# A change to a kernel

A Trainium2 kernel in Tile for eight cores. Each change is traced through the code before it is run; then its result is given, and at the end why.

## The inputs

From the reference program:

~~~python
D_MODEL = 1024
BATCH = 1
SEQ = 512
DEPTH = 2
HEAD_DIM = 64
N_HEADS = D_MODEL // HEAD_DIM
A_GROUPS = ((128, 1), (512, 4), (2048, 16))
A_HEADS_PER_GROUP = N_HEADS // 4
A_HEADS = A_HEADS_PER_GROUP * len(A_GROUPS)
B_HEADS = N_HEADS - A_HEADS
GRID_W = 64
NA_ROWS_MAX = 8
NA_COLS = 16
NA_QCOLS = 16
T5_BUCKETS = 32
T5_MAX_DIST = 1024
CONV_WIDTH = 31
N_EXPERTS = 16
N_GROUPS = 4
TOP_K = 2
D_EXPERT = 512
ALPHA = (2 * DEPTH) ** 0.25
BETA = (8 * DEPTH) ** -0.25
LN_EPS = 1e-5
NEG = -1e30
kernel_name = "hybrid_dilated_natten_conformer_moe_encoder"
_drawn_inputs = setup_float32
def setup_float32(seed: int = 0) -> dict:
    key = jax.random.key(0)
    ks = jax.random.split(key, 24)
    f32 = jnp.float32
    d = D_MODEL
    n_even = (DEPTH + 1) // 2
    n_odd = DEPTH // 2
    def nrm(k, shape, scale):
        return jax.random.normal(k, shape, f32) * scale
    return {
        'x': nrm(ks[0], (BATCH, SEQ, d), 1.0),
        'w_in_attn': nrm(ks[1], (n_even, d, 3 * d), d ** -0.5),
        'w_out_attn': nrm(ks[2], (n_even, d, d), d ** -0.5 * BETA),
        'rel_bias': nrm(ks[3], (T5_BUCKETS, A_HEADS), 0.2),
        'rpb_2d': nrm(ks[4], (n_even, B_HEADS, 2 * NA_ROWS_MAX - 1, 2 * NA_COLS - 1), 0.2),
        'w_pw1': nrm(ks[5], (n_odd, d, 2 * d), d ** -0.5),
        'b_pw1': nrm(ks[6], (n_odd, 2 * d), 0.02),
        'w_dw': nrm(ks[7], (n_odd, CONV_WIDTH, d), CONV_WIDTH ** -0.5),
        'b_dw': nrm(ks[8], (n_odd, d), 0.02),
        'conv_ln_g': 1.0 + nrm(ks[9], (n_odd, d), 0.05),
        'conv_ln_b': nrm(ks[10], (n_odd, d), 0.02),
        'w_pw2': nrm(ks[11], (n_odd, d, d), d ** -0.5 * BETA),
        'b_pw2': nrm(ks[12], (n_odd, d), 0.02),
        'ln_mix_g': 1.0 + nrm(ks[13], (DEPTH, d), 0.05),
        'ln_mix_b': nrm(ks[14], (DEPTH, d), 0.02),
        'ln_ffn_g': 1.0 + nrm(ks[15], (DEPTH, d), 0.05),
        'ln_ffn_b': nrm(ks[16], (DEPTH, d), 0.02),
        'w_router': nrm(ks[17], (d, N_EXPERTS), d ** -0.5),
        'router_bias': nrm(ks[18], (N_EXPERTS,), 0.01),
        'w_gate': nrm(ks[19], (DEPTH, N_EXPERTS, d, D_EXPERT), d ** -0.5),
        'w_up': nrm(ks[20], (DEPTH, N_EXPERTS, d, D_EXPERT), d ** -0.5),
        'w_down': nrm(ks[21], (DEPTH, N_EXPERTS, D_EXPERT, d), D_EXPERT ** -0.5 * BETA),
    }
def setup_float32(seed=0):
    import zlib
    import numpy as np
    out = dict(_drawn_inputs(seed))
    spreads = {}
    factors = {'rel_bias': 3.398,
     'rpb_2d': 3.16,
     'b_pw1': 8.0,
     'b_dw': 3.338,
     'conv_ln_b': 3.807,
     'b_pw2': 3.007,
     'conv_ln_g': 2.758}
    for name, (base, spread) in spreads.items():
        noise = np.random.default_rng([zlib.crc32(name.encode()), seed]).standard_normal(out[name].shape)
        drawn = base * np.exp(spread * noise) if base else spread * noise
        out[name] = __import__('jax').numpy.asarray(drawn.astype(out[name].dtype))
    for name, factor in factors.items():
        out[name] = (out[name] * factor).astype(out[name].dtype)
    return out
def setup_inputs():
    return {k: jnp.asarray(v).astype(jnp.bfloat16) for k, v in setup_float32(0).items()}
~~~

## The kernel

This version passes the check below.

~~~python
import math
from contextlib import ExitStack
import ml_dtypes
import numpy as np
import concourse.bass as bass
from concourse import mybir
BF = mybir.dt.bfloat16
F32 = mybir.dt.float32
U32 = mybir.dt.uint32
I32 = mybir.dt.int32
E_ = mybir.EngineType
ENGINES = (E_.PE, E_.DVE, E_.Activation)
A = mybir.AluOpType
F = mybir.ActivationFunctionType
AX = mybir.AxisListType
GROUP = [list(range(8))]
S, D, H = 512, 1024, 512
ALPHA = 4 ** 0.25
EPS = 1e-5
NEG = -1e30
CAP = 128
TAPS = 31
def input_shard_spec():
    e = ("core_a", "core_b", "hbm")
    return {
        "w_gate": (None, e, None, None),
        "w_up": (None, e, None, None),
        "w_down": (None, e, None, None),
        "w_dw": (None, None, e),
        "b_dw": (None, e),
    }
def _bucket_onehot():
    rel = np.arange(1024) - 511
    n = np.abs(rel)
    nf = np.maximum(n, 1).astype(np.float32)
    large = 8 + (np.log(nf / np.float32(8)) / np.float32(math.log(1024 / 8)) * np.float32(8)).astype(np.int32)
    large = np.minimum(large, 15)
    b = np.where(rel > 0, 16, 0) + np.where(n < 8, n, large)
    return (np.arange(32)[:, None] == b[None, :]).astype(np.float32)
def _masks():
    d = np.arange(896)[None, :] + np.arange(128)[:, None] - 511
    out = []
    for dil in (1, 4, 16):
        out.append((d % dil == 0) & (np.abs(d) <= 64 * dil))
    w0 = np.clip((127 - np.arange(128)) % 64 - 8, 0, 48)[:, None]
    k = np.arange(896)[None, :] % 64
    out.append((k >= w0) & (k < w0 + 16))
    return np.where(np.stack(out), 0.0, NEG)
def kernel(tc, ins, outs):
    with tc.manual_schedule():
        with ExitStack() as es:
            _kernel(tc, ins, outs, es)
def _kernel(tc, ins, outs, es):
    nc = tc.nc
    bf16 = ml_dtypes.bfloat16
    PE, DV, AC, PL = nc.tensor, nc.vector, nc.scalar, nc.gpsimd
    idx = np.arange(128)
    eye = np.eye(128, dtype=np.float32)
    anti = eye[::-1]
    ahi = float(np.float32(ALPHA).astype(bf16))
    alo = float(np.float32(ALPHA - ahi).astype(bf16))
    dup = (idx[None, :] % 64 == np.arange(128)[:, None]).astype(np.float32)
    tri = (np.arange(128)[:, None] < (idx[None, :] % 64)).astype(np.float32) - 1024.0 * dup
    iota = np.tile(np.arange(CAP, dtype=np.float32)[None, :], (128, 1))
    cb_np = np.concatenate([eye, anti, ahi * eye, alo * eye, tri, np.ones((128, 128), np.float32), iota], 1)
    cb_d = nc.inline_tensor(cb_np.astype(bf16), name="c_bf")
    pairm = 0.5 * ((idx[:, None] % 64) == (idx[None, :] % 64)).astype(np.float32)
    cf_np = np.concatenate([pairm, eye, np.ones((128, 128)), np.full((128, 16), -0.5), np.tile([[0.0, EPS, 0.0, 0.0]], (128, 4)),
                            pairm * np.where(idx < 64, 1.0, -1.0)[:, None]], 1).astype(np.float32)
    cf_d = nc.inline_tensor(np.ascontiguousarray(cf_np), name="c_f32")
    onehot_d = nc.inline_tensor(_bucket_onehot().astype(bf16), name="c_onehot")
    masks_d = nc.inline_tensor(_masks().astype(bf16), name="c_masks")
    pid = nc.sync.partition_id()
    vpid = nc.vector.partition_id()
    snap = nc.sync.snap
    wp = es.enter_context(tc.sbuf_pool(name="wp", bufs=1))
    sp = es.enter_context(tc.sbuf_pool(name="sp", bufs=1))
    ap2 = es.enter_context(tc.sbuf_pool(name="ap2", bufs=3))
    dp = es.enter_context(tc.tile_pool(name="dp", bufs=1, space=bass.MemoryType.DRAM))
    pp = es.enter_context(tc.psum_pool(name="pp", bufs=8))
    dma = nc.sync.dma_start
    def ps(name, dt=F32):
        return pp.tile([128, 512] if dt == F32 else [128, 1024], dt, name=name, tag="b")
    def after(ins_, *on):
        for o in on:
            tc.add_manual_dep(ins_.ins, o.ins.name, mybir.DependencyInfo(mybir.DependencyClass.Sync, mybir.DependencyReason.DATA), reason="load order")
    class Exchange:
        def __init__(self, *bufs):
            self.cm = tc.collective(replica_groups=GROUP, shared_outs=list(bufs), sems=len(bufs))
            self.cc = self.cm.__enter__()
            self.bufs, self.n = bufs, 0
        def send(self, in_ap, out_ap=None, **kw):
            sem, full = self.cc.sems[self.n], self.bufs[self.n]
            self.n += 1
            inc = self.cc.remote_dma_broadcast_einops(full if out_ap is None else out_ap, in_ap, remote_sem=sem, **kw)
            self.cc.wait_inc(sem, inc, acquire=[full])
            if self.n == len(self.bufs):
                self.cm.__exit__(None, None, None)
    def T(shape, name, dt=F32, tag=None):
        return sp.tile(shape, dt, name=name, **({"tag": tag} if tag else {}))
    x = ins["x"]
    cb = wp.tile([128, 768 + CAP], BF, name="cb")
    cf = wp.tile([128, 544], F32, name="cf")
    ident, anti_, ahi_, alo_, trim, ones = (cb[:, i * 128:i * 128 + 128] for i in range(6))
    iota_ = cb[:, 768:768 + CAP]
    pairm_, eyef, onef, nhalf, epsf = cf[:, 0:128], cf[:, 128:256], cf[:, 256:384], cf[:, 384:400], cf[:, 400:416]
    difm_ = cf[:, 416:544]
    relb = wp.tile([32, 16], BF, name="relb")
    warm_in = wp.tile([128, 512], BF, name="warm_in")
    DV.memset(warm_in[:], 0.0)
    DV.memset(relb[:], 0.0)
    def warm(n):
        p = ps(f"warm{len(warmed)}")
        warmed.append(n)
        for _ in range(n):
            PE.matmul(p[:], warm_in[:, 0:128], warm_in[:], start=True, stop=True)
    warmed = []
    oneh = T([32, 1024], "oneh", BF, "xe")
    tv = dp.tile([16, 1024], BF, name="tv")
    dma(tv[12:16, :].rearrange("h (a b) -> (h a) b", b=128), warm_in[0:32, 0:128])
    dma(relb[:, 0:12], ins["rel_bias"][:, :])
    dma(oneh[:], onehot_d[:])
    dma(cb[:], cb_d[:])
    xt_tok = T([128, 4, D], "xt_tok", BF, "xg")
    xv = x[0, :, :].rearrange("(t p) d -> p t d", p=128)
    for t in range(4):
        dma(xt_tok[:, t, :], xv[:, t, :])
    dma(tv[12:16, 48:48 + 960].rearrange("h (i s) -> h i s", s=64)[:, :, 0:31], ins["rpb_2d"][0, :, :, :])
    tvs = T([16, 1024], "tvs", BF, "yd")
    warm(7)
    for i in range(2):
        p = ps(f"tvp{i}")
        PE.matmul(p[0:16, :], relb[:], oneh[:, i * 512:i * 512 + 512], start=True, stop=True)
        DV.tensor_copy(tvs[:, i * 512:i * 512 + 512], p[0:16, :])
    win = wp.tile([128, 8, 3, 128], BF, name="win", tag="win")
    isb = snap((pid + 2) // 8)
    offs = (pid * 128 + isb * 1536, pid * 128 + isb * 1024 + 768, pid * 128 + isb * 512 + 1536)
    wi = ins["w_in_attn"]
    def load_win(n):
        dma(win[:, :, n, :], wi[0, :, bass.ds(snap(offs[n]), 128)].rearrange("(k p) c -> p k c", p=128))
    load_win(2)
    dma(tv[0:12, :], tvs[0:12, :])
    load_win(0)
    load_win(1)
    mask = T([128, 896], "mask", BF, "P")
    dma(mask[:], masks_d[bass.ds(snap(pid // 2), 1), :, :].rearrange("o p k -> (o p) k"))
    bw = T([128, 2, 896], "bw", BF, "ysend")
    for hh in range(2):
        row = tv[bass.ds(snap(pid * 2 + hh), 1), :]
        src = bass.AP(row.tensor, row.offset, [[1, 128], [1, 896]])
        dma(bw[:, hh, :], src)
    dma(cf[:], cf_d[:])
    wdw = wp.tile([32, 128], BF, name="wdw")
    DV.memset(wdw[:], 0.0)
    dma(wdw[0:TAPS, :], ins["w_dw"][0, :, :])
    x_own = sp.tile([128, 512], BF, name="x_own")
    xo = x[0, :, :].rearrange("(t s a) (h c) -> s h t a c", t=4, s=8, h=2)
    for h in range(2):
        dma(x_own[h * 64:h * 64 + 64, :], xo[bass.ds(pid, 1), h, :, :, :].rearrange("o t a c -> (o t) a c"))
    wout = wp.tile([128, 8, D], BF, name="wout", tag="w16")
    wov = ins["w_out_attn"][0, :, :].rearrange("(k p) d -> p k d", p=128)
    for i in range(4):
        dma(wout[:, 2 * i:2 * i + 2, :], wov[:, 2 * i:2 * i + 2, :])
    def bc_half(ap1d, name, tag=None):
        t = wp.tile([128, 512], BF, name=name, tag=tag or name)
        for h in range(2):
            dma(t[h * 64:h * 64 + 64, :], ap1d[:, h * 512:h * 512 + 512].broadcast_to([64, 512]))
        return t
    lng, lnb = [None] * 4, [None] * 4
    def load_ln(i):
        key = "ln_ffn" if i % 2 else "ln_mix"
        lng[i] = bc_half(ins[key + "_g"][i // 2:i // 2 + 1, :], f"lg{i}", f"lg{i % 2}")
        lnb[i] = bc_half(ins[key + "_b"][i // 2:i // 2 + 1, :], f"lb{i}", f"lb{i % 2}")
    load_ln(0)
    wr = wp.tile([128, 8, 16], BF, name="wr")
    dma(wr[:], ins["w_router"][:, :].rearrange("(k p) e -> p k e", p=128))
    lcol = wp.tile([128, 2, 2, 8], BF, name="lcol")
    for l in range(2):
        for i, key in enumerate(("ln_mix_g", "ln_mix_b")):
            dma(lcol[:, l, i, :], ins[key][l, :].rearrange("(r c) -> c r", c=128))
    rbias = wp.tile([64, 16], BF, name="rbias")
    dma(rbias[:], ins["router_bias"][:].rearrange("(o e) -> o e", o=1).broadcast_to([64, 16]))
    W = {}
    def moe_tile(l, key):
        kk, n = (4, 1024) if key == "w_down" else (8, 512)
        W[key, l] = wp.tile([128, 2, kk, n], BF, name=f"{key}{l}", tag=f"{key}{l}")
    def load_moe(l, key, e, part, gate=()):
        t = W[key, l]
        kk = t.shape[2] // 2
        ks = slice(part * kk, part * kk + kk)
        d_ = dma(t[:, e, ks, :], ins[key][l, e, :, :].rearrange("(k p) n -> p k n", p=128)[:, ks, :])
        after(d_, *gate)
    for key in ("w_gate", "w_up", "w_down"):
        moe_tile(0, key)
    xT = wp.tile([128, 8, S], BF, name="xT", tag="w_down1")
    vx = sp.tile([128, 4, 2, 65], BF, name="vx")
    DV.memset(vx[:], 1.0)
    def trans_x(t):
        p = ps(f"xTp{t}", BF)
        for k in range(8):
            PE.transpose(p[:, k * 128:k * 128 + 128], xt_tok[:, t, k * 128:k * 128 + 128], ident)
        (DV.tensor_copy if t % 2 else AC.copy)(xT[:, :, t * 128:t * 128 + 128], p[:].rearrange("p (k c) -> p k c", k=8))
    def vproj(t):
        p = ps(f"v{t}")
        for k in range(8):
            PE.matmul(p[:, 0:128], xT[:, k, t * 128:t * 128 + 128], win[:, k, 2, :], start=(k == 0), stop=(k == 7))
        DV.tensor_copy(vx[:, t, :, 0:64], p[:, 0:128].rearrange("p (h c) -> p h c", h=2))
    for t in range(4):
        trans_x(t)
    for t in range(4):
        vproj(t)
    for c0, c1 in ((384, 896), (0, 384)):
        DV.tensor_tensor(bw[:, :, c0:c1], bw[:, :, c0:c1], mask[:, c0:c1].unsqueeze(1).broadcast_to([128, 2, c1 - c0]), op=A.add)
    qT = sp.tile([128, S], BF, name="qT")
    kT = sp.tile([128, S], BF, name="kT")
    for n, dst in ((0, qT), (1, kT)):
        p = ps(f"qk{n}")
        for k in range(8):
            PE.matmul(p[:], win[:, k, n, :], xT[:, k, :], start=(k == 0), stop=(k == 7))
        if n == 0:
            AC.mul(dst[:], p[:], 0.125)
        else:
            AC.copy(dst[:], p[:])
    warm(3)
    pw = ps("pwt", BF)
    PE.transpose(pw[:, 0:32], wdw[:], ident[0:32, 0:32])
    wdt = sp.tile([128, 32], BF, name="wdt")
    DV.tensor_copy(wdt[:], pw[:, 0:32])
    diag = wp.tile([128, TAPS, 128], BF, name="diag")
    for k in range(0, TAPS, 4):
        n = min(4, TAPS - k)
        PL.tensor_tensor(diag[:, k:k + n, :], ident.unsqueeze(1).broadcast_to([128, n, 128]),
                         wdt[:, k:k + n].unsqueeze(2).broadcast_to([128, n, 128]), op=A.mult)
    osend = sp.tile([128, 4, 136], BF, name="osend")
    orecv = T([64, 8, 136], "orecv", BF)
    ex = Exchange(orecv[:].bitcast(U32))
    prs, poss = {}, {}
    last_exp = {}
    def att_s(i):
        t, hh = divmod(i, 2)
        st = osend[:, t, 128:136].bitcast(F32)
        p = ps(f"s{i}")
        hs = slice(hh * 64, hh * 64 + 64)
        PE.matmul(p[:], anti_, bw[:, hh, 384 - 128 * t:896 - 128 * t], start=True, stop=False)
        PE.matmul(p[:], qT[hs, t * 128:t * 128 + 128], kT[hs, :], start=False, stop=True)
        nm = st[:, 2 + hh:3 + hh]
        DV.tensor_reduce(nm, p[:], axis=AX.X, op=A.max, negate=True)
        pr = ap2.tile([128, 512], BF, name="pr")
        last_exp[i] = AC.activation(pr[:], p[:], F.Exp, bias=nm, scale=1.0)
        prs[i] = pr
    def att_t(i):
        pT = ps(f"pT{i}", BF)
        for kt in range(4):
            PE.transpose(pT[:, kt * 128:kt * 128 + 128], prs[i][:, kt * 128:kt * 128 + 128], ident)
        pts = ap2.tile([128, 4, 128], BF, name="pts")
        (DV.tensor_copy if i % 2 else AC.copy)(pts[:], pT[:, 0:512].rearrange("p (k q) -> p k q", k=4))
        prs[i] = pts
    def att_o(i):
        t, hh = divmod(i, 2)
        if hh == 0:
            poss[t] = ps(f"o{t}")
        po = poss[t]
        for kt in range(4):
            PE.matmul(po[:, hh * 65:hh * 65 + 65], prs[i][:, kt, :], vx[:, kt, hh, :], start=(kt == 0), stop=(kt == 3))
        if hh == 1:
            pv = po[:, 0:130].rearrange("p (h c) -> p h c", h=2)
            DV.tensor_copy(osend[:, t, 0:128].rearrange("p (h c) -> p h c", h=2), pv[:, :, 0:64])
            DV.tensor_copy(osend[:, t, 128:136].bitcast(F32)[:, 0:2], pv[:, :, 64])
    for i in range(8 + 3):
        if i < 8:
            att_s(i)
        if 0 <= i - 2 < 8:
            att_t(i - 2)
        if i - 3 >= 0:
            att_o(i - 3)
    ex.send(osend[:].bitcast(U32), rearrange="R (S a) t f -> S (t a) R f", sizes={"a": 16})
    wrg = wp.tile([128, 2, 8, 16], F32, name="wrg")
    rsum = wp.tile([64, 2, 2, 16], F32, name="rsum")
    prs_ = ps("rsump")
    warm(8)
    for l in range(2):
        PL.tensor_tensor(wrg[:, l], wr[:], lcol[:, l, 0, :].unsqueeze(2).broadcast_to([128, 8, 16]), op=A.mult)
        for i in range(2):
            c0 = (2 * l + i) * 16
            for k in range(8):
                PE.matmul(prs_[0:64, c0:c0 + 16], lcol[:, l, i, k:k + 1].broadcast_to([128, 64]), wr[:, k, :], start=(k == 0), stop=(k == 7))
    AC.copy(rsum[:].rearrange("p l i e -> p (l i e)"), prs_[0:64, 0:64])
    for l in range(2):
        DV.tensor_scalar(rsum[:, l, 0, :], rsum[:, l, 0, :], -1.0, None, op0=A.mult)
    stt = orecv[:, :, 128:136].bitcast(F32)
    nmv = stt[:, 0:6, 2:4].rearrange("p (g r) h -> p g r h", g=3)
    sv = stt[:, 0:6, 0:2].rearrange("p (g r) h -> p g r h", g=3)
    mn = sp.tile([64, 2, 2], F32, name="mn")
    wt = sp.tile([64, 16], F32, name="wt")
    ee = sp.tile([64, 3, 2, 2], F32, name="ee")
    comb0 = DV.tensor_tensor(mn[:], nmv[:, 0], nmv[:, 1], op=A.min)
    DV.reciprocal(wt[:, 12:16].rearrange("p (r h) -> p r h", r=2), stt[:, 6:8, 0:2])
    DV.tensor_tensor(mn[:], mn[:], nmv[:, 2], op=A.min)
    for g in range(3):
        DV.tensor_tensor(ee[:, g], mn[:], nmv[:, g], op=A.subtract)
    AC.activation(ee[:], ee[:], F.Exp)
    es_ = sp.tile([64, 3, 2, 2], F32, name="es_")
    DV.tensor_tensor(es_[:], ee[:], sv, op=A.mult)
    den = sp.tile([64, 2, 2], F32, name="den")
    DV.tensor_reduce(den[:].rearrange("p r h -> p (r h)"), es_[:].rearrange("p g r h -> p (r h) g"), axis=AX.X, op=A.add)
    DV.reciprocal(den[:], den[:])
    DV.tensor_tensor(wt[:, 0:12].rearrange("p (g r) -> p g r", g=3), ee[:].rearrange("p g r h -> p g (r h)"),
                     den[:].rearrange("p r h -> p (r h)").unsqueeze(1).broadcast_to([64, 3, 4]), op=A.mult)
    oc = T([64, 16, 64], "oc", BF, "PT")
    ov = orecv[:, :, 0:128].rearrange("p r (h c) -> p r h c", h=2)
    wv_ = wt[:].rearrange("p (r h) -> p r h", h=2)
    oT = sp.tile([128, 8, 64], BF, name="oT")
    pT = ps("oTp", BF)
    mproj = [ps(f"mproj{q}")[:, 0:256] for q in range(2)]
    for q in range(2):
        PE.matmul(mproj[q], ahi_, x_own[:, q * 256:q * 256 + 256], start=True, stop=False)
        PE.matmul(mproj[q], alo_, x_own[:, q * 256:q * 256 + 256], start=False, stop=False)
    warm(6)
    for i in range(2):
        rs = slice(4 * i, 4 * i + 4)
        DV.tensor_tensor(oc[:, 8 * i:8 * i + 8, :].rearrange("p (r h) c -> p r h c", h=2), ov[:, rs],
                         wv_[:, rs].unsqueeze(3).broadcast_to([64, 4, 2, 64]), op=A.mult)
        for r in range(4 * i, 4 * i + 4):
            PE.transpose(pT[:, r * 64:r * 64 + 64], oc[:, 2 * r:2 * r + 2, :].rearrange("p h c -> p (h c)"), ident[0:64, 0:64])
        AC.copy(oT[:, rs, :], pT[:, 256 * i:256 * i + 256].rearrange("p (r c) -> p r c", r=4))
    def col_pair(out_t, lhs, rhs, q, stop):
        for h in range(2):
            c0 = h * 512 + q * 256
            PE.matmul(out_t[h * 64:h * 64 + 64, :], lhs, rhs[:, c0:c0 + 256], start=False, stop=stop)
    for q in range(2):
        for r in range(8):
            col_pair(mproj[q], oT[:, r, :], wout[:, r, :], q, r == 7)
    for key in ("w_gate", "w_up"):
        for part in range(2):
            load_moe(0, key, 0, part, (comb0,))
    for key in ("w_gate", "w_up"):
        for part in range(2):
            load_moe(0, key, 1, part, (comb0,))
    load_ln(1)
    def ln_stats(y, i):
        st = T([128, 2, 6], f"bs{i}")
        for q in range(2):
            DV.bn_stats(st[:, q, :], y[q])
        mv = T([128, 2], f"mv{i}")
        DV.bn_aggr(mv[:], st[:].rearrange("p j s -> p (j s)"))
        return mv
    def ln_eps(i):
        p = ps(f"lnp{i}")
        PE.matmul(p[:, 0:3], pairm_, epsf[:, 0:3], start=True, stop=False)
        return p
    def ln_rstd(p, mv, i):
        PE.matmul(p[:, 0:2], pairm_, mv[:], start=False, stop=False)
        PE.matmul(p[:, 2:3], difm_, mv[:, 0:1], start=False, stop=True)
        ve = T([128, 2], f"ve{i}")
        rstd = T([128, 1], f"rstd{i}")
        DV.tensor_copy(ve[:], p[:, 1:3])
        DV.scalar_tensor_tensor(ve[:, 0:1], ve[:, 1:2], ve[:, 1:2], ve[:, 0:1], op0=A.mult, op1=A.add)
        PL.tensor_tensor(rstd[:], ve[:, 0:1], nhalf[:, 0:1], op=A.pow)
        mean = T([128, 1], f"mean{i}")
        DV.tensor_copy(mean[:], p[:, 0:1])
        return mean, rstd
    def ln_center(y, mean, i):
        z = T([128, 512], f"z{i}", F32, "lz")
        for q in range(2):
            c = slice(q * 256, q * 256 + 256)
            DV.scalar_tensor_tensor(z[:, c], y[q], mean[:], lng[i][:, c], op0=A.subtract, op1=A.mult)
        return z
    def ln_out(out, z, rstd, i):
        return DV.scalar_tensor_tensor(out, z[:], rstd[:], lnb[i][:], op0=A.mult, op1=A.add)
    def norm_route(y, i, l, hi, lo, gates, exg):
        yc = T([128, 512], f"yc{l}", F32, "f2")
        for q in range(2):
            AC.copy(yc[:, q * 256:q * 256 + 256], y[q])
        mv = ln_stats(y, i)
        pl = ln_eps(i)
        p = ps(f"ycT{l}")
        for j in range(4):
            PE.transpose(p[:, j * 128:j * 128 + 128], yc[:, j * 128:j * 128 + 128], eyef)
        ycT = T([128, 4, 2, 64], f"ycT{l}", F32, "xf")
        for q in range(2):
            AC.copy(ycT[:, 2 * q:2 * q + 2], p[:, q * 256:q * 256 + 256].rearrange("p (j h c) -> p j h c", j=2, h=2))
        mean, rstd = ln_rstd(pl, mv, i)
        lg = ps(f"lgt{l}")
        for j in range(4):
            for h in range(2):
                PE.matmul(lg[0:64, 0:16], ycT[:, j, h, :], wrg[:, l, h * 4 + j, :], start=(j == 0 and h == 0), stop=(j == 3 and h == 1))
        warm(9)
        z = ln_center(y, mean, i)
        tl = T([64, 16], f"tl{l}")
        DV.scalar_tensor_tensor(tl[:], rsum[:, l, 0, :], mean[0:64, :], lg[0:64, 0:16], op0=A.mult, op1=A.add)
        DV.scalar_tensor_tensor(tl[:], tl[:], rstd[0:64, :], rsum[:, l, 1, :], op0=A.mult, op1=A.add)
        ex_ = T([64, 16], f"ex{l}")
        AC.activation(ex_[:], tl[:], F.Exp, scale=-1.0)
        last = ln_out(hi[:], z, rstd, i)
        exg.send(hi[:], repeat="R p f -> S p R f")
        sc = T([64, 16], f"sc{l}")
        DV.tensor_scalar(sc[:], ex_[:], 1.0, None, op0=A.add)
        DV.reciprocal(sc[:], sc[:])
        sel = T([64, 16], f"sel{l}")
        DV.tensor_tensor(sel[:], sc[:], rbias[:], op=A.add)
        s4 = sel[:].rearrange("p (g a b) -> p g a b", g=4, a=2)
        pr6 = T([64, 4, 6], f"pr6{l}")
        DV.tensor_tensor(pr6[:, :, 0:4].rearrange("p g (b c) -> p g b c", b=2), s4[:, :, 0, :].unsqueeze(3).broadcast_to([64, 4, 2, 2]),
                         s4[:, :, 1, :].unsqueeze(2).broadcast_to([64, 4, 2, 2]), op=A.add)
        DV.tensor_tensor(pr6[:, :, 4:6], s4[:, :, :, 0], s4[:, :, :, 1], op=A.add)
        grp = T([64, 4], f"grp{l}")
        gm = T([64, 1], f"gm{l}")
        DV.tensor_reduce(gm[:], pr6[:], axis=AX.XY, op=A.max)
        DV.tensor_reduce(grp[:], pr6[:], axis=AX.X, op=A.max)
        pen = T([64, 4], f"pen{l}")
        DV.tensor_scalar(pen[:], grp[:], gm[:], -1e30, op0=A.is_lt, op1=A.mult)
        v = T([64, 16], f"v_{l}")
        DV.tensor_tensor(v[:].rearrange("p (g a) -> p g a", g=4), sel[:].rearrange("p (g a) -> p g a", g=4),
                         pen[:].unsqueeze(2).broadcast_to([64, 4, 4]), op=A.add)
        m8 = T([64, 8], f"m8{l}")
        DV.max(m8[:], v[:])
        DV.scalar_tensor_tensor(gates[:, 0:16], v[:], m8[:, 1:2], sc[:], op0=A.is_ge, op1=A.mult, accum_out=gates[:, 16:17])
        exg.send(gates[:], repeat="R p f -> S p R f")
        xf = T([128, 512], f"xf{l}", F32, "xf")
        ln_out(xf[:], z, rstd, i)
        DV.tensor_tensor(lo[:], xf[:], hi[:], op=A.subtract)
        return last
    def residual(p, hi, lo):
        PE.matmul(p, ahi_, hi, start=True, stop=False)
        PE.matmul(p, alo_, hi, start=False, stop=False)
        PE.matmul(p, ahi_, lo, start=False, stop=False)
    def spill(l, count, posf, g2, xg, ysend, base=CAP):
        with tc.If(count > base, name=f"spill{l}_{base}"):
            u = f"{l}_{base}"
            DV.tensor_scalar(posf[:], posf[:], 1024.0 - base if base == CAP else -float(CAP), None, op0=A.add)
            P = T([128, 8, 2, CAP], f"P{u}", BF, "P")
            for r in range(8):
                DV.tensor_tensor(P[:, r], iota_.unsqueeze(1).broadcast_to([128, 2, CAP]),
                                 posf[:, r].unsqueeze(2).broadcast_to([128, 2, CAP]), op=A.is_equal)
            xe = T([128, 2, 4, 2, CAP], f"xe{u}", BF, "xe")
            for j in range(4):
                for h in range(2):
                    pa = ps(f"ga{u}{j}{h}")
                    hs = slice(h * 64, h * 64 + 64)
                    for r in range(8):
                        PE.matmul(pa[:, 0:2 * CAP], xg[hs, r, j * 128:j * 128 + 128],
                                  P[hs, r, :, :].rearrange("p e c -> p (e c)"), start=(r == 0), stop=(r == 7))
                    AC.copy(xe[:, h, j, :, :], pa[:, 0:2 * CAP].rearrange("p (e c) -> p e c", e=2))
            pgs = ps(f"pgs{u}")
            for e in range(2):
                for r in range(8):
                    PE.matmul(pgs[0:CAP, e:e + 1], P[0:64, r, e, :], g2[:, r, e:e + 1], start=(r == 0), stop=(r == 7))
            gs = T([128, 2], f"gs{u}")
            DV.tensor_copy(gs[0:CAP, :], pgs[0:CAP, 0:2])
            PT = T([128, 2, 8, 64], f"PT{u}", BF, "PT")
            yd = T([128, 2, D], f"yd{u}", BF, "yd")
            for e in range(2):
                ppt = ps(f"ppt{u}{e}", BF)
                for r in range(8):
                    PE.transpose(ppt[0:CAP, r * 64:r * 64 + 64], P[0:64, r, e, :], ident[0:64, 0:64])
                AC.copy(PT[0:CAP, e, :, :], ppt[0:CAP, 0:512].rearrange("p (r c) -> p r c", r=8))
                hid = gate_up(l, e, xe, u)
                down(l, e, hid, gs, yd, u)
            for q in range(2):
                for r in range(0, 8, 2):
                    dst = ysend[:, q, r:r + 2, :]
                    DV.tensor_tensor(dst, scatter(PT, yd, q, r, u), dst, op=A.add)
            if base + CAP < S:
                spill(l, count, posf, g2, xg, ysend, base + CAP)
    def gate_up(l, e, xe, u):
        n = 4 * CAP
        pg, pu = ps(f"pg{u}{e}"), ps(f"pu{u}{e}")
        for dst, w in ((pg, W["w_gate", l]), (pu, W["w_up", l])):
            for m in range(4):
                for k in range(8):
                    PE.matmul(dst[:, m * CAP:m * CAP + CAP], w[:, e, k, m * 128:m * 128 + 128],
                              xe[:, k // 4, k % 4, e, :], start=(k == 0), stop=(k == 7))
        th = T([128, n], f"th{u}{e}", F32, "f2")
        AC.activation(th[:], pg[:, 0:n], F.Tanh, scale=0.5)
        DV.scalar_tensor_tensor(th[:], th[:], 1.0, pg[:, 0:n], op0=A.add, op1=A.mult)
        hid = T([128, 4, CAP], f"hid{u}{e}", BF, f"hid{e}")
        DV.tensor_tensor(hid[:], th[:].rearrange("p (m c) -> p m c", m=4), pu[:, 0:n].rearrange("p (m c) -> p m c", m=4), op=A.mult)
        return hid
    def down(l, e, hid, gs, yd, u):
        for half in range(2):
            py = ps(f"py{u}{e}{half}")
            for m in range(4):
                PE.matmul(py[0:CAP, :], hid[:, m, :], W["w_down", l][:, e, m, half * 512:half * 512 + 512], start=(m == 0), stop=(m == 3))
            dst = yd[0:CAP, e, half * 512:half * 512 + 512]
            if half:
                DV.tensor_scalar(dst, py[0:CAP, :], gs[0:CAP, e:e + 1], None, op0=A.mult)
            else:
                AC.activation(dst, py[0:CAP, :], F.Copy, scale=gs[0:CAP, e:e + 1])
    def scatter(PT, yd, q, r, u):
        py = ps(f"ys{u}{q}{r}")
        for rr in range(2):
            for e in range(2):
                for h in range(2):
                    PE.matmul(py[h * 64:h * 64 + 64, rr * 256:rr * 256 + 256], PT[0:CAP, e, r + rr, :],
                              yd[0:CAP, e, h * 512 + q * 256:h * 512 + q * 256 + 256], start=(e == 0), stop=(e == 1))
        return py[:].rearrange("p (r c) -> p r c", r=2)
    def moe(hi, lo, l, xg, gall, hooks):
        yr = [T([128, 8, 256], f"yr{l}{q}", BF, f"yr{q}") for q in range(2)]
        exy = Exchange(yr[0][:], yr[1][:])
        g2 = T([64, 8, 2], f"g2{l}", BF)
        mk = T([64, 8, 2], f"mk{l}", BF)
        gsel = gall[:, :, bass.ds(vpid * 2, 2)]
        got = DV.tensor_scalar(mk[:], gsel, 0.0, None, op0=A.is_gt)
        hooks["routed"](got)
        pos = ps(f"pos{l}")
        PE.matmul(pos[:, 0:16], trim[0:64, :], mk[:].rearrange("p r e -> p (r e)"), start=True, stop=False)
        for r in range(7):
            n = 7 - r
            PE.matmul(pos[:, 2 * r + 2:16].rearrange("p (r e) -> p r e", e=2), ones[0:64, :], mk[:, r:r + 1, :].broadcast_to([64, n, 2]),
                      start=False, stop=(r == 6))
        wsr = T([64, 8], f"wsr{l}")
        DV.reciprocal(wsr[:], gall[:, :, 16])
        DV.scalar_tensor_tensor(g2[:], gsel, 0.5, wsr[:].unsqueeze(2).broadcast_to([64, 8, 2]), op0=A.mult, op1=A.mult)
        posb = T([128, 8, 2], f"posb{l}", BF)
        DV.tensor_scalar(posb[:], pos[:, 0:16].rearrange("p (r e) -> p r e", e=2), 1024.0, None, op0=A.add)
        pcnt = ps(f"cnt{l}")
        for r in range(8):
            PE.matmul(pcnt[0:1, 0:2], ones[0:64, 0:1], mk[:, r, :], start=(r == 0), stop=(r == 7))
        P = T([128, 8, 2, CAP], f"P{l}", BF, "P")
        for r in range(0, 8, 2):
            DV.tensor_tensor(P[:, r:r + 2].rearrange("p r e c -> p (r e) c"), iota_.unsqueeze(1).broadcast_to([128, 4, CAP]),
                             posb[:, r:r + 2].rearrange("p r e -> p (r e)").unsqueeze(2).broadcast_to([128, 4, CAP]), op=A.is_equal)
        posf = T([128, 8, 2], f"posf{l}")
        DV.tensor_copy(posf[:], pos[:, 0:16].rearrange("p (r e) -> p r e", e=2))
        most = T([1, 1], f"most{l}", I32)
        DV.tensor_reduce(most[:], pcnt[0:1, 0:2], axis=AX.X, op=A.max)
        count = nc.values_load(most[0:1, 0:1], engines=ENGINES, min_val=0, max_val=S)
        xe = T([128, 2, 4, 2, CAP], f"xe{l}", BF, "xe")
        for j in range(4):
            pa = [ps(f"ga{l}{j}{h}") for h in range(2)]
            for r in range(8):
                for h in range(2):
                    hs = slice(h * 64, h * 64 + 64)
                    PE.matmul(pa[h][:, 0:2 * CAP], xg[hs, r, j * 128:j * 128 + 128],
                              P[hs, r, :, :].rearrange("p e c -> p (e c)"), start=(r == 0), stop=(r == 7))
            for h in range(2):
                (DV.tensor_copy if h else AC.copy)(xe[:, h, j, :, :], pa[h][:, 0:2 * CAP].rearrange("p (e c) -> p e c", e=2))
        hid = [gate_up(l, 0, xe, l)]
        pgs = ps(f"pgs{l}")
        for e in range(2):
            for r in range(8):
                PE.matmul(pgs[0:CAP, e:e + 1], P[0:64, r, e, :], g2[:, r, e:e + 1], start=(r == 0), stop=(r == 7))
        gs = T([128, 2], f"gs{l}")
        DV.tensor_copy(gs[0:CAP, :], pgs[0:CAP, 0:2])
        PT = T([128, 2, 8, 64], f"PT{l}", BF, "PT")
        ppt = ps(f"ppt{l}", BF)
        for e in range(2):
            for r in range(8):
                PE.transpose(ppt[0:CAP, e * 512 + r * 64:e * 512 + r * 64 + 64], P[0:64, r, e, :], ident[0:64, 0:64])
            AC.copy(PT[0:CAP, e, :, :], ppt[0:CAP, e * 512:e * 512 + 512].rearrange("p (r c) -> p r c", r=8))
        hid.append(gate_up(l, 1, xe, l))
        hooks["ffn"]()
        yd = T([128, 2, D], f"yd{l}", BF, "yd")
        for e in range(2):
            down(l, e, hid[e], gs, yd, l)
        ysend = T([128, 2, 8, 256], f"ysend{l}", BF, "ysend")
        for q in range(2):
            for r in range(0, 8, 2):
                (DV.tensor_copy if (r // 2) % 2 else AC.copy)(ysend[:, q, r:r + 2, :], scatter(PT, yd, q, r, l))
        spill(l, count, posf, g2, xg, ysend)
        for q in range(2):
            exy.send(ysend[:, q], rearrange="R p S f -> S p R f")
        y = [ps(f"yacc{l}{q}")[:, 0:256] for q in range(2)]
        for q in range(2):
            c = slice(q * 256, q * 256 + 256)
            residual(y[q], hi[:, c], lo[:, c])
        warm(7)
        for q in range(2):
            for r in range(8):
                PE.matmul(y[q], ident, yr[q][:, r, :], start=False, stop=(r == 7))
        return y
    hi1 = sp.tile([128, 512], BF, name="hi1", tag="hi")
    lo1 = sp.tile([128, 512], BF, name="lo1", tag="lo")
    xg = T([128, 8, 512], "xg0", BF, "xg")
    gall = T([64, 8, 17], "gall0")
    gates = T([64, 17], "gates0")
    exg = Exchange(xg[:], gall[:])
    norm_route(mproj, 0, 0, hi1, lo1, gates, exg)
    wpw1 = wp.tile([128, 8, 2, 128], BF, name="wpw1", tag="win")
    bpw1 = wp.tile([128, 2], BF, name="bpw1")
    bdw = wp.tile([128, 1], BF, name="bdw")
    cgb = wp.tile([128, 2, 8], BF, name="cgb")
    late = {}
    def load_conv():
        for n in range(2):
            o = snap(pid * 128 + n * 1024)
            dma(wpw1[:, :, n, :], ins["w_pw1"][0, :, bass.ds(o, 128)].rearrange("(k p) c -> p k c", p=128))
            dma(bpw1[:, n:n + 1], ins["b_pw1"][0, bass.ds(o, 128)].rearrange("(c o) -> c o", o=1))
        dma(bdw[:], ins["b_dw"][0, :].rearrange("(c o) -> c o", o=1))
        dma(cgb[:, 0, :], ins["conv_ln_g"][0, :].rearrange("(r c) -> c r", c=128))
        dma(cgb[:, 1, :], ins["conv_ln_b"][0, :].rearrange("(r c) -> c r", c=128))
        late["bpw2"] = bc_half(ins["b_pw2"][0:1, :], "bpw2")
    def load_pw2():
        t = wp.tile([128, 8, D], BF, name="wpw2", tag="w16")
        v = ins["w_pw2"][0, :, :].rearrange("(k p) d -> p k d", p=128)
        for i in range(4):
            dma(t[:, 2 * i:2 * i + 2, :], v[:, 2 * i:2 * i + 2, :])
        late["wpw2"] = t
    def routed0(got):
        for e in range(2):
            for part in range(2):
                load_moe(0, "w_down", e, part, (got,))
        load_conv()
        load_pw2()
        for key in ("w_gate", "w_up", "w_down"):
            moe_tile(1, key)
        for key in ("w_gate", "w_up"):
            for e in range(2):
                for part in range(2):
                    load_moe(1, key, e, part)
    nop = lambda *a: None
    p = moe(hi1, lo1, 0, xg, gall, {"routed": routed0, "ffn": nop})
    hi2 = sp.tile([128, 512], BF, name="hi2", tag="hi2")
    xf2 = sp.tile([128, 512], F32, name="xf2", tag="xf")
    cx = T([128, 8, 512], "cx", BF, "xg")
    exc = Exchange(cx[:])
    mv = ln_stats(p, 1)
    pl = ln_eps(1)
    mean, rstd = ln_rstd(pl, mv, 1)
    warm(5)
    z = ln_center(p, mean, 1)
    ln_out(hi2[:], z, rstd, 1)
    ln_out(xf2[:], z, rstd, 1)
    pT2 = ps("x2Tp", BF)
    for j in range(4):
        PE.transpose(pT2[:, j * 128:j * 128 + 128], hi2[:, j * 128:j * 128 + 128], ident)
    x2T = T([128, 512], "x2T", BF, "kT")
    AC.copy(x2T[:], pT2[:, 0:512])
    exc.send(x2T[:], repeat="R p f -> S p R f")
    warm(9)
    lo2 = sp.tile([128, 512], BF, name="lo2", tag="lo")
    DV.tensor_tensor(lo2[:], xf2[:], hi2[:], op=A.subtract)
    DV.tensor_scalar(cgb[:], cgb[:], 0.5, None, op0=A.mult)
    bp = T([128, 3], "bp")
    DV.tensor_copy(bp[:, 0:1], bpw1[:, 0:1])
    DV.tensor_scalar(bp[:, 1:2], bpw1[:, 1:2], 0.5, None, op0=A.mult)
    DV.tensor_copy(bp[:, 2:3], bdw[:])
    up = T([128, 544], "up", BF, "osend")
    DV.memset(up[:], 0.0)
    cr = T([128, 8, 64], "cr", BF, "vx")
    load_ln(2)
    load_ln(3)
    exr = Exchange(cr[:])
    cxv = cx[:].rearrange("p r (j h t a) -> p j h t r a", j=4, h=2, t=4)
    pc = [ps("pca"), ps("pcg")]
    for n in (1, 0):
        for j in range(4):
            for h in range(2):
                first = PE.matmul(pc[n][:], wpw1[:, h * 4 + j, n, :], cxv[:, j, h], start=(j == 0 and h == 0), stop=(j == 3 and h == 1))
    for e in range(2):
        for part in range(2):
            load_moe(1, "w_down", e, part, (first,))
    sg = T([128, 512], "sg", F32, "f2")
    AC.activation(sg[:], pc[1][:], F.Tanh, scale=0.5, bias=bp[:, 1:2])
    DV.tensor_scalar(sg[:], sg[:], 0.5, 0.5, op0=A.mult, op1=A.add)
    DV.scalar_tensor_tensor(up[:, 15:527], pc[0][:], bp[:, 0:1], sg[:], op0=A.add, op1=A.mult)
    pcv = ps("pcv")
    for k in range(TAPS):
        PE.matmul(pcv[:], diag[:, k, :], up[:, k:k + 512], start=(k == 0), stop=(k == TAPS - 1))
    warm(6)
    cs = T([128, 8, 64], "cs", BF, "qT")
    AC.activation(cs[:].rearrange("p s (t a) -> p t s a", t=4), pcv[:].rearrange("p (t s a) -> p t s a", t=4, s=8), F.Identity, bias=bp[:, 2:3])
    exr.send(cs[:], rearrange="R c S p -> S c R p")
    sq = T([128, 8, 64], "sq", F32, "lz")
    xcg = T([128, 8, 64], "xcg", F32, "f2")
    cv = T([128, 8, 64], "cv", BF, "sq")
    th = T([128, 8, 64], "cth", F32, "yr0")
    for i in range(2):
        AC.activation(sq[:, 4 * i:4 * i + 4], cr[:, 4 * i:4 * i + 4], F.Square)
    pm = ps("pmean")
    pmr = ps("pmeanr")
    for r in range(8):
        PE.matmul(pm[0:64, 0:1], cr[:, r, :], ones[:, 0:1], start=(r == 0), stop=(r == 7))
    for r in range(8):
        PE.matmul(pmr[:, 0:64], ones, cr[:, r, :], start=(r == 0), stop=(r == 7))
    pv = ps("pvar")
    for r in range(8):
        PE.matmul(pv[0:64, 0:1], sq[:, r, :], onef[:, 0:1], start=(r == 0), stop=(r == 7))
    warm(3)
    ms = T([64, 4], "ms")
    mean = T([128, 64], "cmean")
    DV.tensor_scalar(ms[:, 0:1], pm[0:64, 0:1], -1.0 / 1024, None, op0=A.mult)
    DV.tensor_scalar(mean[:], pmr[:, 0:64], -1.0 / 1024, None, op0=A.mult)
    DV.tensor_scalar(ms[:, 1:2], ms[:, 0:1], ms[:, 0:1], -1.0, op0=A.mult, op1=A.mult)
    for i in range(2):
        q = slice(4 * i, 4 * i + 4)
        DV.tensor_tensor(xcg[:, q], cr[:, q], mean[:].unsqueeze(1).broadcast_to([128, 4, 64]), op=A.add)
    DV.tensor_scalar(ms[:, 1:2], ms[:, 1:2], EPS, None, op0=A.add)
    DV.scalar_tensor_tensor(ms[:, 2:3], pv[0:64, 0:1], 1.0 / 1024, ms[:, 1:2], op0=A.mult, op1=A.add)
    PL.tensor_tensor(ms[:, 3:4], ms[:, 2:3], nhalf[0:64, 0:1], op=A.pow)
    DV.tensor_tensor(xcg[:], xcg[:], cgb[:, 0, :].unsqueeze(2).broadcast_to([128, 8, 64]), op=A.mult)
    dg = T([64, 64], "dg")
    DV.tensor_scalar(dg[:], eyef[0:64, 0:64], ms[:, 3:4], None, op0=A.mult)
    pR = ps("pR")
    PE.matmul(pR[:, 0:64], onef[0:64, :], dg[:], start=True, stop=True)
    for i in range(2):
        q = slice(4 * i, 4 * i + 4)
        DV.tensor_tensor(xcg[:, q], xcg[:, q], pR[:, 0:64].unsqueeze(1).broadcast_to([128, 4, 64]), op=A.mult)
        DV.tensor_tensor(xcg[:, q], xcg[:, q], cgb[:, 1, q].unsqueeze(2).broadcast_to([128, 4, 64]), op=A.add)
        AC.activation(th[:, q], xcg[:, q], F.Tanh)
    for i in range(2):
        q = slice(4 * i, 4 * i + 4)
        DV.scalar_tensor_tensor(cv[:, q], th[:, q], 1.0, xcg[:, q], op0=A.add, op1=A.mult)
    pc2 = [ps(f"pc2{q}")[:, 0:256] for q in range(2)]
    for q in range(2):
        c = slice(q * 256, q * 256 + 256)
        residual(pc2[q], hi2[:, c], lo2[:, c])
        PE.matmul(pc2[q], ident, late["bpw2"][:, c], start=False, stop=False)
    for rr in range(2):
        for q in range(2):
            for r in range(4 * rr, 4 * rr + 4):
                col_pair(pc2[q], cv[:, r, :], late["wpw2"][:, r, :], q, r == 7)
    hi3 = sp.tile([128, 512], BF, name="hi3", tag="hi")
    lo3 = sp.tile([128, 512], BF, name="lo3", tag="lo")
    xg3 = T([128, 8, 512], "xg1", BF, "xg")
    gall3 = T([64, 8, 17], "gall1")
    gates3 = T([64, 17], "gates1")
    exg3 = Exchange(xg3[:], gall3[:])
    norm_route(pc2, 2, 1, hi3, lo3, gates3, exg3)
    p = moe(hi3, lo3, 1, xg3, gall3, {"routed": nop, "ffn": nop})
    x4 = sp.tile([128, 512], BF, name="x4", tag="hi2")
    xo4 = T([128, 8, 512], "xo4", BF, "xg")
    exo = Exchange(xo4[:])
    mv = ln_stats(p, 3)
    pl = ln_eps(3)
    mean, rstd = ln_rstd(pl, mv, 3)
    z = ln_center(p, mean, 3)
    ln_out(x4[:], z, rstd, 3)
    exo.send(x4[:], repeat="R p f -> S p R f")
    od = outs[0][0, :, :].rearrange("(t r a) (h c) -> h t a r c", t=4, r=8, h=2)
    for h in range(2):
        for t in range(4):
            (nc.sync if t % 2 else nc.scalar).dma_start(od[h, t], xo4[h * 64 + t * 16:h * 64 + t * 16 + 16, :, :])
~~~

## The check

Each version is built for the chip and then run in the instruction-level simulator with its race detector on. The run must end, and the outputs must be finite and agree with the reference within bounds. A version can fail by a data race, a semaphore race, a deadlock, NaN or inf, wrong values, a read of memory that it has not written, or a refusal by the build. The simulator fills memory that was never written with NaN and refuses most reads of bytes that still belong to an earlier tile. Tile gives a tile its slot at its first write; tiles of one tag take their slots in the order in which the code first writes them, while other ready work may be reordered; a deadlock over slots is found when the kernel is built.

## Change 1, to the kernel above

~~~diff
--- before.py
+++ after.py
@@ -117,21 +117,19 @@
     warmed = []
     oneh = T([32, 1024], "oneh", BF, "xe")
     tv = dp.tile([16, 1024], BF, name="tv")
-    dma(tv[12:16, :].rearrange("h (a b) -> (h a) b", b=128), warm_in[0:32, 0:128])
+    xt_tok = T([128, 4, D], "xt_tok", BF, "xg")
+    xv = x[0, :, :].rearrange("(t p) d -> p t d", p=128)
+    dma(xt_tok[:, 0, :], xv[:, 0, :])
+    dma(cb[:, 0:128], cb_d[:, 0:128])
+    dma(xt_tok[:, 1, :], xv[:, 1, :])
     dma(relb[:, 0:12], ins["rel_bias"][:, :])
     dma(oneh[:], onehot_d[:])
-    dma(cb[:], cb_d[:])
-    xt_tok = T([128, 4, D], "xt_tok", BF, "xg")
-    xv = x[0, :, :].rearrange("(t p) d -> p t d", p=128)
-    for t in range(4):
+    for t in range(2, 4):
         dma(xt_tok[:, t, :], xv[:, t, :])
+    dma(tv[12:16, :].rearrange("h (a b) -> (h a) b", b=128), warm_in[0:32, 0:128])
+    dma(cb[:, 128:], cb_d[:, 128:])
     dma(tv[12:16, 48:48 + 960].rearrange("h (i s) -> h i s", s=64)[:, :, 0:31], ins["rpb_2d"][0, :, :, :])
     tvs = T([16, 1024], "tvs", BF, "yd")
-    warm(7)
-    for i in range(2):
-        p = ps(f"tvp{i}")
-        PE.matmul(p[0:16, :], relb[:], oneh[:, i * 512:i * 512 + 512], start=True, stop=True)
-        DV.tensor_copy(tvs[:, i * 512:i * 512 + 512], p[0:16, :])
     win = wp.tile([128, 8, 3, 128], BF, name="win", tag="win")
     isb = snap((pid + 2) // 8)
     offs = (pid * 128 + isb * 1536, pid * 128 + isb * 1024 + 768, pid * 128 + isb * 512 + 1536)
@@ -139,8 +137,25 @@
     def load_win(n):
         dma(win[:, :, n, :], wi[0, :, bass.ds(snap(offs[n]), 128)].rearrange("(k p) c -> p k c", p=128))
     load_win(2)
+    load_win(0)
+    xT = wp.tile([128, 8, S], BF, name="xT", tag="w_down1")
+    vx = sp.tile([128, 4, 2, 65], BF, name="vx")
+    DV.memset(vx[:], 1.0)
+    def trans_x(t):
+        p = ps(f"xTp{t}", BF)
+        for k in range(8):
+            PE.transpose(p[:, k * 128:k * 128 + 128], xt_tok[:, t, k * 128:k * 128 + 128], ident)
+        (DV.tensor_copy if t % 2 else AC.copy)(xT[:, :, t * 128:t * 128 + 128], p[:].rearrange("p (k c) -> p k c", k=8))
+    warm(4)
+    trans_x(0)
+    trans_x(1)
+    for i in range(2):
+        p = ps(f"tvp{i}")
+        PE.matmul(p[0:16, :], relb[:], oneh[:, i * 512:i * 512 + 512], start=True, stop=True)
+        DV.tensor_copy(tvs[:, i * 512:i * 512 + 512], p[0:16, :])
     dma(tv[0:12, :], tvs[0:12, :])
-    load_win(0)
+    trans_x(2)
+    trans_x(3)
     load_win(1)
     mask = T([128, 896], "mask", BF, "P")
     dma(mask[:], masks_d[bass.ds(snap(pid // 2), 1), :, :].rearrange("o p k -> (o p) k"))
@@ -192,21 +207,13 @@
         after(d_, *gate)
     for key in ("w_gate", "w_up", "w_down"):
         moe_tile(0, key)
-    xT = wp.tile([128, 8, S], BF, name="xT", tag="w_down1")
-    vx = sp.tile([128, 4, 2, 65], BF, name="vx")
-    DV.memset(vx[:], 1.0)
-    def trans_x(t):
-        p = ps(f"xTp{t}", BF)
-        for k in range(8):
-            PE.transpose(p[:, k * 128:k * 128 + 128], xt_tok[:, t, k * 128:k * 128 + 128], ident)
-        (DV.tensor_copy if t % 2 else AC.copy)(xT[:, :, t * 128:t * 128 + 128], p[:].rearrange("p (k c) -> p k c", k=8))
+    for part in range(2):
+        load_moe(0, "w_gate", 0, part)
     def vproj(t):
         p = ps(f"v{t}")
         for k in range(8):
             PE.matmul(p[:, 0:128], xT[:, k, t * 128:t * 128 + 128], win[:, k, 2, :], start=(k == 0), stop=(k == 7))
         DV.tensor_copy(vx[:, t, :, 0:64], p[:, 0:128].rearrange("p (h c) -> p h c", h=2))
-    for t in range(4):
-        trans_x(t)
     for t in range(4):
         vproj(t)
     for c0, c1 in ((384, 896), (0, 384)):
@@ -284,9 +291,6 @@
             c0 = (2 * l + i) * 16
             for k in range(8):
                 PE.matmul(prs_[0:64, c0:c0 + 16], lcol[:, l, i, k:k + 1].broadcast_to([128, 64]), wr[:, k, :], start=(k == 0), stop=(k == 7))
-    AC.copy(rsum[:].rearrange("p l i e -> p (l i e)"), prs_[0:64, 0:64])
-    for l in range(2):
-        DV.tensor_scalar(rsum[:, l, 0, :], rsum[:, l, 0, :], -1.0, None, op0=A.mult)
     stt = orecv[:, :, 128:136].bitcast(F32)
     nmv = stt[:, 0:6, 2:4].rearrange("p (g r) h -> p g r h", g=3)
     sv = stt[:, 0:6, 0:2].rearrange("p (g r) h -> p g r h", g=3)
@@ -323,6 +327,9 @@
         for r in range(4 * i, 4 * i + 4):
             PE.transpose(pT[:, r * 64:r * 64 + 64], oc[:, 2 * r:2 * r + 2, :].rearrange("p h c -> p (h c)"), ident[0:64, 0:64])
         AC.copy(oT[:, rs, :], pT[:, 256 * i:256 * i + 256].rearrange("p (r c) -> p r c", r=4))
+    AC.copy(rsum[:].rearrange("p l i e -> p (l i e)"), prs_[0:64, 0:64])
+    for l in range(2):
+        DV.tensor_scalar(rsum[:, l, 0, :], rsum[:, l, 0, :], -1.0, None, op0=A.mult)
     def col_pair(out_t, lhs, rhs, q, stop):
         for h in range(2):
             c0 = h * 512 + q * 256
@@ -330,13 +337,9 @@
     for q in range(2):
         for r in range(8):
             col_pair(mproj[q], oT[:, r, :], wout[:, r, :], q, r == 7)
-    for key in ("w_gate", "w_up"):
+    for key, e in (("w_up", 0), ("w_gate", 1)):
         for part in range(2):
-            load_moe(0, key, 0, part, (comb0,))
-    for key in ("w_gate", "w_up"):
-        for part in range(2):
-            load_moe(0, key, 1, part, (comb0,))
-    load_ln(1)
+            load_moe(0, key, e, part, (comb0,))
     def ln_stats(y, i):
         st = T([128, 2, 6], f"bs{i}")
         for q in range(2):
@@ -524,7 +527,6 @@
         DV.tensor_copy(posf[:], pos[:, 0:16].rearrange("p (r e) -> p r e", e=2))
         most = T([1, 1], f"most{l}", I32)
         DV.tensor_reduce(most[:], pcnt[0:1, 0:2], axis=AX.X, op=A.max)
-        count = nc.values_load(most[0:1, 0:1], engines=ENGINES, min_val=0, max_val=S)
         xe = T([128, 2, 4, 2, CAP], f"xe{l}", BF, "xe")
         for j in range(4):
             pa = [ps(f"ga{l}{j}{h}") for h in range(2)]
@@ -557,14 +559,15 @@
         for q in range(2):
             for r in range(0, 8, 2):
                 (DV.tensor_copy if (r // 2) % 2 else AC.copy)(ysend[:, q, r:r + 2, :], scatter(PT, yd, q, r, l))
-        spill(l, count, posf, g2, xg, ysend)
-        for q in range(2):
-            exy.send(ysend[:, q], rearrange="R p S f -> S p R f")
+        count = nc.values_load(most[0:1, 0:1], engines=ENGINES, min_val=0, max_val=S)
         y = [ps(f"yacc{l}{q}")[:, 0:256] for q in range(2)]
         for q in range(2):
             c = slice(q * 256, q * 256 + 256)
             residual(y[q], hi[:, c], lo[:, c])
-        warm(7)
+        warm(6)
+        spill(l, count, posf, g2, xg, ysend)
+        for q in range(2):
+            exy.send(ysend[:, q], rearrange="R p S f -> S p R f")
         for q in range(2):
             for r in range(8):
                 PE.matmul(y[q], ident, yr[q][:, r, :], start=False, stop=(r == 7))
@@ -597,9 +600,12 @@
             dma(t[:, 2 * i:2 * i + 2, :], v[:, 2 * i:2 * i + 2, :])
         late["wpw2"] = t
     def routed0(got):
+        for part in range(2):
+            load_moe(0, "w_up", 1, part, (got,))
         for e in range(2):
             for part in range(2):
-                load_moe(0, "w_down", e, part, (got,))
+                load_moe(0, "w_down", e, part)
+        load_ln(1)
         load_conv()
         load_pw2()
         for key in ("w_gate", "w_up", "w_down"):
~~~

### Trace

1. The hunks, in order.
- Start-up loads: reordered; `cb` is loaded in two DMAs (columns 0:128 and 128:896); `xt_tok` (tag `xg`) comes before `oneh` (tag `xe`); the zero fill of `tv[12:16]` is later.
- `warm(7)` and `tvp` leave their place; `xT` (tag `w_down1`), `vx` and `trans_x` move up; `warm(4)`, two transposes, `tvp`, two transposes.
- `load_win(0)` moves ahead of the `tv[0:12]` store.
- `load_moe(0, "w_gate", 0, part)` is issued early and ungated.
- The `rsum` evacuation of bank `prs_` moves behind the `oT` copies.
- Gated loads become `w_up` e0 and `w_gate` e1; `w_up` e1 and `load_ln(1)` go to `routed0`; `w_down` loses its gate.
- In `moe`, the `y` banks with `residual` and `warm(6)` move ahead of `spill` and the sends; `values_load` moves later, to just before them.

2. `cb` split. `cb_np` has six 128-column blocks plus `iota`, 128 wide: 896 columns, matching `[128, 768 + CAP]`. The two DMAs cover 0:128 and 128:896 with no gap. Readers before the second DMA in program order: none, since `trans_x` comes later and takes only `ident`, columns 0:128. `anti_`, `ahi_`, `trim`, `iota_` are read from `att_s` onward. Both writes precede every read in the trace, so Tile sees the true dependencies. The destinations are disjoint in bytes.

3. `tv`. Is the zero fill still before the bias rows it must not erase? The order is `dma(tv[12:16, :]...warm_in...)`, then `cb`, then `dma(tv[12:16, 48:48 + 960]...)`. Issue order alone would not order the two writes' completion on the DMA engines, but they overlap in one tile, so a wait follows from the write-after-write dependency. `tv[0:12]` is stored from `tvs` after both `tvp` copies, and the `bw` reads follow all three. Rows 0..15 are all written before the `row` access.

4. Early PE order and cycles. SP issues xt_tok 0, cb head, xt_tok 1, `relb`, `oneh`, xt_tok 2 and 3, the `tv` fill, cb tail, rpb rows, `load_win(2)`, `load_win(0)`, and then the store of `tvs`, which waits for VectorE.
PE: `warm(4)`, `trans_x(0)` (xt 0, cb head), `trans_x(1)`, `tvp0`, `tvp1`, `trans_x(2)`, `trans_x(3)`. Each of those inputs was issued before the waiting store. Could `load_win(1)`, placed after the store, block something the store needs? It feeds only `qk1`, which PE runs after `vproj`; `tvs` needs only `relb` and `oneh`. VectorE: memset `vx`, copy of xT 1, `tvs` halves, copy of xT 3. No circle exists.
Banks so far: warm, xTp0, xTp1, tvp0, tvp1, xTp2, xTp3: seven, each evacuated by a copy that waits on nothing later.

5. Moved names. `trans_x` uses `xT`, `xt_tok`, `ident`, `ps`, all bound above it. `warm` uses `warmed`, bound just after its definition and before the call. `vproj` writes its `vx` slices after the memset, in order. Tag `w_down1`: `xT` is first written well before `W["w_down",1]`, as the tag needs. Tag `xg`: `xt_tok` is still the first tenant; `xg0` is entered through `Exchange` much later, after the transposes in program order.

6. Weights of layer 0. `w_gate` e0: early; `w_up` e0 and `w_gate` e1: the `comb0` loop; `w_up` e1: `routed0`; `w_down` e0, e1: `routed0`. Two parts each, so twelve loads cover all. `hooks["routed"](got)` runs in `moe` before any `gate_up`, so `gate_up(0, 1, ...)` reads `w_up` e1 after its write in the trace. Tags `w_gate0` and `w_up0` have no earlier tenant, so the dropped gates guarded no memory; they were "load order" edges only. The `got` gate depends on the received `gall`; `exg.send(gates)` precedes it in the code, so SP waits for something already started.

7. `load_ln(1)`. `lng[1]` and `lnb[1]` are first used in `ln_center(p, mean, 1)` and `ln_out`, after `moe` layer 0 returns; `routed0` has filled them by then. Tags `lg1`, `lb1` go next to `load_ln(3)`, later. `norm_route` for layer 0 uses index 0. Nothing reads `None`.

8. `rsum`. Bank `prs_` now stays live over `oTp`, `mproj0`, `mproj1` and `warm6`: five banks at most, under eight. ScalarE runs the `rsum` copy after the second `oT` copy, which waits for transposes fed by `oc`; VectorE has issued `oc` before the negation. No engine waits backwards. First reader: `tl` in `norm_route`, after the negation. No later matmul writes the `prs_` bank before its release.

9. `values_load`. `most` has its own tag `most{l}` and is written by VectorE before the load. `count` is used only by `spill`, which follows. The operand is unchanged, and the load still precedes the `If`.

10. `y` before `spill`: the serious question. `y[0]`, `y[1]` are opened by `residual` (`start=True`), stay open across the `If`, and close at `r == 7` after `exy.send`. Inside, spill first-writes eight `ga`, `pgs`, two `ppt`, four `pg`/`pu`, four `py`, eight `ys` tiles: 27 per level, and levels nest at bases 128, 256, 384. Do they have banks? Two of eight are held, leaving six from the free pool. The most a level needs at once is small: `pg` and `pu` together, or a few `ga`; every one is read by an `AC.copy` or VectorE operation inside the level and then free. A strictly rotating allocator would hand `y`'s bank out at the seventh tile and wait for a release after the `If`. Slots, however, come from the pool of free ones, so a held bank is skipped. The printed lines do not show the allocator itself.

11. Does anything in `spill` damage the sums? The Trainium skill's PSUM page says a `first_mm` clears has-written bits over its own 2 KiB bank and the quadrants written. `y[q]` are `[:, 0:256]` of separate whole-bank tiles, and the spill tiles lie in other banks, so the bits survive. VectorE and ScalarE reads there touch other banks as well.

12. `residual` inputs: `hi` and `lo` are written in `norm_route`; spill writes neither. `ysend` is still altered by spill before `exy.send`, so the sent data include the spilled tokens. The PE matmul on `yr[q]` follows the send's `wait_inc(..., acquire=[full])`. Both layers use the same route; after layer 1 the `y` banks go to `ln_stats(p, 3)`.

13. Weighing. Loads, moved names and tags all keep writer before reader, and no wait runs backwards. The riskiest access is the open `y` pair across `spill`, met at build time if banks were handed out in rotation; it is closed by `pp` having `bufs=8` with free-slot allocation, and by each spill bank's evacuation inside its level. Forecast: the version should pass, with a slot deadlock as the residual risk.

Verdict before the run: it passes the check (chance of passing: 80 in 100).

### Result

The version deadlocked.

~~~text
concourse.bass_interp.DeadlockException: Deadlock detected!
Tile ga0_12800_1171 (needed by I-1159, BassTileConditionalBlock from kernel.py::431) is waiting for a slot of tag 'b' of pool 'pp' (bufs=8); only 2 of that tag's slots are held (by yacc00_1144, yacc01_1145), but this control-flow block can't start until as many are free as its body uses.
Tile lg3_2383 (needed by I-2384, InstDMACopy from kernel.py::182) is waiting for a slot of tag 'lg1' of pool 'wp' (bufs=1); all of that tag's slots are held by lg1_700.
If the tiles on a line above must be live at the same time, raise bufs= for their tag or give some of them another tag.
Core 0, ins I-2296, InstRemoteDMABroadcastHostgenTriggerAnt from kernel.py::95 deadlocked waiting for instruction I-1866, InstTensorTensor from kernel.py::465 to complete in instruction I-2296
Core 0, ins I-2296, InstRemoteDMABroadcastHostgenTriggerAnt from kernel.py::95 deadlocked waiting for instruction I-1487, InstTensorTensor from kernel.py::465 to complete in instruction I-2296
Core 0, ins I-2296, InstRemoteDMABroadcastHostgenTriggerAnt from kernel.py::95 deadlocked waiting for inst
~~~

## Trying a fix

The first line says the conditional block cannot start until tag `b` of `pp` has as many free slots as its body uses; only two of eight are held, by `yacc00_1144` and `yacc01_1145`. So the demand, not printed, exceeds six. Step 10 counted single levels instead of this reservation for the whole body. The moved `residual` calls open both banks before `spill`; their last matmuls need `yr`, filled by sends of `ysend`, which follow the block. That is a circle. The `lg3_2383` wait on `lg1_700` likely follows, since layer norm 1 reads `y`; so likely do the waits of I-2296. The message is cut. A repair can start the block before `y` takes slots. Moving `spill` alone keeps `residual` and `warm(6)` ahead of the sends; `pp` already fills all eight banks.

~~~diff
--- before.py
+++ after.py
@@ -561,4 +561,5 @@
                 (DV.tensor_copy if (r // 2) % 2 else AC.copy)(ysend[:, q, r:r + 2, :], scatter(PT, yd, q, r, l))
         count = nc.values_load(most[0:1, 0:1], engines=ENGINES, min_val=0, max_val=S)
+        spill(l, count, posf, g2, xg, ysend)
         y = [ps(f"yacc{l}{q}")[:, 0:256] for q in range(2)]
         for q in range(2):
@@ -566,5 +567,4 @@
             residual(y[q], hi[:, c], lo[:, c])
         warm(6)
-        spill(l, count, posf, g2, xg, ysend)
         for q in range(2):
             exy.send(ysend[:, q], rearrange="R p S f -> S p R f")
~~~

At the block every earlier `b` tile has readers that do not depend on the block, so all eight slots can become free, as in the passing kernel. `y` then takes two, and `warm(6)` one. The sends still follow every change to `ysend`. `lg1` is released once layer norm 1 runs. The remaining risk is a fault in the start-up or weight-load moves that the deadlock hid; none shows in their order. Chance of passing: 88 in 100.

The patched version passed the check.

The run confirms that moving `spill` ahead of `y` removes the deadlock; the patched version was not run on a chip. No run tested the start-up and load moves alone. The patch cures the fault, giving up `residual` and `warm(6)` ahead of the `If` but keeping them ahead of the sends. "every earlier `b` tile has readers" is false: `warm` tiles have none and need only their matmuls done.

## Why change 1 failed

The message gives the deciding rule: a control-flow block cannot start until as many slots of a tag are free as its body uses. It applies to the whole body at its entry. The same body, with 27 tiles a level, fits the tag's 8 slots in the passing kernel, so its tiles do reuse slots. In the passing kernel `spill` and both sends came before the first write of either `yacc` tile, so no tile held across the block shared its tag.

On a chip. The build stops while the instructions are being ordered, so no program exists and nothing reaches a chip.

The trace in hindsight. Step 10 found the place and closed it wrongly: "The most a level needs at once is small" and "a held bank is skipped". It assumed that it is enough for tiles inside the `If` to get slots one by one as they free, with no demand at the block's entry. A Tile `If` is scheduled as one discrete unit, so the demand to compare is what the whole body uses, set against what is free at entry. The printed code gave the numbers to weigh: 27 first writes of tag `b` a level, `bufs=8`, two `yacc` tiles held until after `exy.send`. That the block waits at entry comes from the message, which shows only that the use exceeds 6, not how it is counted.

Step 13 repeated the false closure, though it named the pair and kept a slot deadlock as the remaining risk. Its "no wait runs backwards" is false too: the block waits for slots whose release needs the sends behind it. Step 4 says every early bank is evacuated by a copy; the `warm` tile has no reader and is simply done after its matmuls. Step 11 is sound about the has-written bits but does not touch slots.

To carry over. When a change moves a tile's first write ahead of a Tile `If` and its last use stays behind it, count the slots of that tag that the whole body uses against those left at entry. Here a body of 27 tiles a level could not share a tag of 8 slots with two tiles held across it.
